# State-space and convolution block with a seven-product squared-ReLU MLP

A Trainium2 kernel in Tile, and a series of changes to it. Each change is traced through the code, then its result is given.

The kernel projects 2048 tokens in four blocks of 512, runs a state-space branch and a gated convolution branch, and stages their results in DRAM tiles `y_d` and `yc_d`. `branch` multiplies both by `w_out` into PSUM and evacuates into `o`, `rows_out` forms the residual rows and their normalised copies in `x1_d` and `hn_d`, and the MLP then works on quarters combined as in Strassen's scheme, seven products per step. For `mm3` each fp32 operand is split into a high and a low F32R part, and three matmuls of the parts are added. `T` and `G` are scheduled in code order while the other engines may be reordered; Tile tracks reads and writes of each tile, inserts the waits and hands out slots at first writes. Pools of the first phase (`act`, `prm`, `ssm`) are followed by `XL`, `XR`, `W`, `L`, `R` and later `U`.

## The inputs

The reference program's inputs, by name, type and shape:

~~~text
x: float32 [1, 2048, 1024]
g_pre_mix: float32 [1, 1024]
w_in: float32 [1, 1024, 2048]
lam_re: float32 [1, 32, 64]
lam_im: float32 [1, 32, 64]
log_dt: float32 [1, 32]
b_re: float32 [1, 32, 64, 16]
b_im: float32 [1, 32, 64, 16]
c_re: float32 [1, 32, 16, 64]
c_im: float32 [1, 32, 16, 64]
d_skip: float32 [1, 32, 16]
w_glu: float32 [1, 512, 512]
conv_w: float32 [1, 3, 512]
g_ssm_out: float32 [1, 512]
g_conv_out: float32 [1, 512]
w_out: float32 [1, 1024, 1024]
g_post_mix: float32 [1, 1024]
g_pre_mlp: float32 [1, 1024]
w_up: float32 [1, 1024, 4096]
w_down: float32 [1, 4096, 1024]
g_post_mlp: float32 [1, 1024]
~~~

## The kernel

This version passes the check below. Parts that the changes do not touch are left out, as marked.

~~~python
import math
from contextlib import ExitStack
from itertools import chain, zip_longest
import concourse.bass as bass
import concourse.tile as tile
from concourse import mybir
from concourse._compat import with_exitstack
from concourse.masks import make_identity
F32 = mybir.dt.float32
F32R = mybir.dt.float32r
BF16 = mybir.dt.bfloat16
I32 = mybir.dt.int32
AF = mybir.ActivationFunctionType
ALU = mybir.AluOpType
PSUM = bass.MemoryType.PSUM
DRAM = bass.MemoryType.DRAM
P = 128
LINE = 16
D = 1024
L = 2048
DM = 512
NG = 32
NS = 64
GH = 16
DFF = 4096
EPS = 1e-6
TC = 8
NCH = L // TC
BLK = 512
HALF = 1024
CB = BLK // TC
MAGIC = 1.5 * 2.0**23
# ... lines 33 to 35 left out
EXP_C = [1.0 / math.factorial(k) for k in range(1, 8)]
SIN_C = [(-1.0) ** k / math.factorial(2 * k + 1) for k in range(1, 7)]
COS_C = [(-1.0) ** k / math.factorial(2 * k) for k in range(1, 8)]
# ... lines 39 to 42 left out
TWO_PI_BELOW = 6.283185
GELU_A = 1.0 / 0.044715
GELU_S = 2.0 * math.sqrt(2.0 / math.pi) * 0.044715
# ... lines 46 to 75 left out
):
    nc = tc.nc
    V, A, G, T = nc.vector, nc.scalar, nc.gpsimd, nc.tensor
    def mm3(ps, lhs, rhs, start, stop):
        (lh, ll), (rh, rl) = lhs, rhs
        T.matmul(ps, lh, rh, start=start, stop=False)
        T.matmul(ps, lh, rl, start=False, stop=False)
        T.matmul(ps, ll, rh, start=False, stop=stop)
    ctx.enter_context(tc.manual_schedule(engines={mybir.EngineType.PE, mybir.EngineType.Pool}))
    const = ctx.enter_context(tc.tile_pool(name="const", bufs=1))
    dram = ctx.enter_context(tc.tile_pool(name="dram", bufs=1, space=DRAM))
    ident = const.tile([P, P], F32, name="ident")
    make_identity(nc, ident)
    ones = const.tile([P, P], F32, name="ones")
    G.memset(ones, 1.0)
    nhalf = const.tile([P, 8], F32, name="nhalf")
    G.memset(nhalf, -0.5)
    gpm = const.tile([P, 8], F32, name="gpm")
    nc.scalar.dma_start(out=gpm, in_=g_pre_mix)
    epsr = const.tile([P, 16], F32, name="epsr")
    A.activation(epsr[:, 0:1], nhalf[:, 0:1], AF.Square)
    rho = const.tile([P, 16], F32, name="rho")
    u_d = [dram.tile([8, P, NCH], F32, name=f"u_d{q}") for q in range(4)]
    y_d = [dram.tile([8, P, NCH], F32, name=f"y_d{q}") for q in range(4)]
    yc_d = [dram.tile([P, L], F32, name=f"yc_d{i}") for i in range(4)]
    x1_d = [dram.tile([P, D], F32, name=f"x1_d{t}") for t in range(16)]
    hn_d = [[dram.tile([P, 4, 512], F32, name=f"hn_d{h}{t}") for t in range(4)] for h in range(2)]
    hs_d = [{j: dram.tile([P, 4, 512], F32, name=f"hs_d{h}{j}") for j in (1, 3, 4, 6, 7)} for h in range(2)]
    hid_d = [{j: [dram.tile([P, 512], F32, name=f"hid_d{h}{j}{q}") for q in range(16)] for j in range(1, 8)}
             for h in range(2)]
    def rstd(dst, src, n, inv, tmp):
        G.tensor_scalar(tmp[:, :n], src, inv, EPS, op0=ALU.mult, op1=ALU.add)
        G.tensor_tensor(dst, tmp[:, :n], nhalf[:, :n], op=ALU.pow)
    pa = ExitStack()
    pl = ExitStack()
    prm = pl.enter_context(tc.tile_pool(name="prm", bufs=1, reuse_waits="tile"))
    ssm = pl.enter_context(tc.tile_pool(name="ssm", bufs=1, reuse_waits="tile"))
    act = pa.enter_context(tc.tile_pool(name="act", bufs=1, side="right", reuse_waits="tile"))
    psA = pa.enter_context(tc.tile_pool(name="psA", bufs=1, space=PSUM))
    def ps_tile(tag, shape=(P, BLK)):
        return psA.tile(list(shape), F32, name=tag, bufs={"mm": 4, "S": 1, "Y": 1, "pr": 2}[tag])
    def wrk():
        return act.tile([P, BLK], F32, name="wrk", bufs=6)
    def raw_tile():
        return act.tile([P, BLK], F32, name="raw", bufs=6)
    xt_v = xt.rearrange("(k p) t -> p k t", p=P)
    xb = {}
    ztail = act.tile([P, 4, 2], F32, name="ztail", bufs=1)
    G.memset(ztail, 0.0)
    rb = act.tile([P, 4, BLK], F32, name="rb", bufs=1)
    sqa = {}
    def load_x_k(blk, k, sums):
        raw = raw_tile()
        nc.sync.dma_start(out=raw, in_=xt_v[:, k, blk * BLK:(blk + 1) * BLK])
        h = act.tile([P, BLK], F32R, name="xh", bufs=16)
        l = act.tile([P, BLK], F32R, name="xl", bufs=16)
        A.activation(h, raw, AF.Copy, scale=gpm[:, k:k + 1])
        V.scalar_tensor_tensor(l, raw, gpm[:, k:k + 1], h.bitcast(F32), op0=ALU.mult, op1=ALU.subtract)
        xb.setdefault(blk, {})[k] = (h, l)
        if sums:
            sum_x_k(blk, k, raw)
        return raw
    def sum_x_k(blk, k, raw):
        if k == 0:
            sqa[blk] = wrk()
            A.activation(sqa[blk], raw, AF.Square)
        else:
            s = wrk()
            A.activation(s, raw, AF.Square)
            (G if blk == 0 else V).tensor_tensor(sqa[blk], sqa[blk], s, op=ALU.add)
    def split(dst_h, dst_l, raw, eng):
        A.activation(dst_h, raw, AF.Copy)
        eng.tensor_tensor(dst_l, raw, dst_h.bitcast(F32), op=ALU.subtract)
    def load_w(src, eng):
        raw = raw_tile()
        nc.sync.dma_start(out=raw, in_=src)
        h = act.tile([P, DM], F32R, name="wh", bufs=8)
        l = act.tile([P, DM], F32R, name="wl", bufs=8)
        split(h, l, raw, eng)
        return h, l
    def load_cv(ct):
        a, b = (load_w(w_cv[ct][:, j, :], V) for j in range(2))
        return [(w[0][:, P * k:P * k + P], w[1][:, P * k:P * k + P]) for w in (a, b) for k in range(4)]
    def proj(ps, w, blk):
        for k in range(8):
            mm3(ps, w[k], xb[blk][k], k == 0, k == 7)
    pss = {}
    def rho_ss(blk):
        p = ps_tile("pr", (P, 4))
        for t in range(4):
            T.matmul(p[:, t:t + 1], sqa[blk][:, t * P:(t + 1) * P], ones[:, 0:1], start=True, stop=True)
        tmp = act.tile([P, 4], F32, name="rtmp", bufs=3)
        V.tensor_scalar(tmp, p, 1.0 / D, EPS, op0=ALU.mult, op1=ALU.add)
        V.tensor_scalar(epsr[:, 4 * blk:4 * blk + 4], tmp, EPS, None, op0=ALU.mult)
        G.tensor_tensor(rho[:, 4 * blk:4 * blk + 4], tmp, nhalf[:, :4], op=ALU.pow)
        rho_dg(blk)
    dgs = {}
    def rho_dg(blk):
        dgs[blk] = []
        for t in range(4):
            dg = act.tile([P, P], F32, name="dg", bufs=4)
            G.tensor_scalar(dg, ident, rho[:, 4 * blk + t:4 * blk + t + 1], 1.0, op0=ALU.mult, op1=ALU.mult)
            dgs[blk].append(dg)
    def rho_bc(blk):
        p = ps_tile("pr")
        for t in range(4):
            T.matmul(p[:, t * P:(t + 1) * P], ones, dgs[blk][t], start=True, stop=True)
        A.activation(rb[:, blk, :], p, AF.Copy)
    def u_out(q, blk, ps):
        ut = wrk().rearrange("p (s c) -> p s c", s=8)
        V.tensor_tensor(ut, ps.rearrange("p (c s) -> p s c", s=8),
                        rb[:, blk, :].rearrange("p (c s) -> p s c", s=8), op=ALU.mult)
        nc.sync.dma_start(out=u_d[q][:, :, blk * CB:(blk + 1) * CB].rearrange("s p c -> p s c"), in_=ut)
    def big():
        return ssm.tile([P, 2, NCH], F32, name="big", bufs=7)
    NP = 48
    def t16(name):
        return prm.tile([P, NP], F32, name=name, tag="pv", bufs=18)
    def tmp16():
        return prm.tile([P, NP], F32, name="ptmp", bufs=8)
    def vexp(dst, src, scale=1.0):
        xs = tmp16()
        V.tensor_scalar(xs, src, scale, 88.7, op0=ALU.mult, op1=ALU.min)
        V.tensor_scalar(xs, xs, -88.0, None, op0=ALU.max)
        k = tmp16()
        V.tensor_scalar(k, xs, 1.0 / math.log(2.0), MAGIC, op0=ALU.mult, op1=ALU.add)
        V.tensor_scalar(k, k, MAGIC, 127.0, op0=ALU.subtract, op1=ALU.min)
        r = tmp16()
        V.scalar_tensor_tensor(r, k, -LN2_HI, xs, op0=ALU.mult, op1=ALU.add)
        V.scalar_tensor_tensor(r, k, -LN2_LO, r, op0=ALU.mult, op1=ALU.add)
        q = tmp16()
        V.tensor_scalar(q, r, EXP_C[6], None, op0=ALU.mult)
        for i in range(5, -1, -1):
            V.scalar_tensor_tensor(q, q, EXP_C[i], r, op0=ALU.add, op1=ALU.mult)
        ki = prm.tile([P, NP], I32, name="ki", bufs=1)
        V.tensor_scalar(ki, k, 127.0, float(2**23), op0=ALU.add, op1=ALU.mult)
        V.scalar_tensor_tensor(dst, q, 1.0, ki.bitcast(F32), op0=ALU.add, op1=ALU.mult)
    pm = {}
    def ssm_params():
        ld = lambda ap, n: cl(ap, n)
        def cl(ap, name, shape=(P, NP)):
            t = prm.tile(list(shape), F32, name=name)
            nc.sync.dma_start(out=t, in_=ap)
            return t
        io = prm.tile([P, 32], F32, name="iota")
# ... lines 221 to 224 left out
        hpi = prm.tile([P, LINE], F32, name="hpi")[:, :1]
        G.memset(hpi, math.pi / 2)
        toep = []
        for i in range(2):
            t = prm.tile([P, 4, P], F32, name=f"toep{i}")
# ... lines 230 to 250 left out
        r8 = prm.tile([P, NP], F32, name="r8")
        vexp(r8, lrdt, 8.0)
        wh = t16("whi")
        V.tensor_scalar(wh.bitcast(I32), w.bitcast(I32), -4096, None, op0=ALU.bitwise_and)
        wl = t16("wlo")
        V.tensor_tensor(wl, w, wh, op=ALU.subtract)
        t1 = t16("t1")
        V.tensor_scalar(t1, wh, INV_C1, None, op0=ALU.mult)
        n1 = tmp16()
        V.tensor_scalar(n1, t1, MAGIC, MAGIC, op0=ALU.add, op1=ALU.subtract)
        f1 = t16("f1")
        V.tensor_tensor(f1, t1, n1, op=ALU.subtract)
# ... lines 263 to 293 left out
        pr = prm.tile([P, NP, 9], F32, name="powr")
        pi = prm.tile([P, NP, 9], F32, name="powi")
# ... lines 296 to 299 left out
        for m in (1, 2, 4):
# ... lines 301 to 304 left out
            ta = ssm.tile([P, NP, 4], F32, name="ta", tag="big", bufs=7)
            tb = ssm.tile([P, NP, 4], F32, name="tb", tag="big", bufs=7)
# ... lines 307 to 309 left out
            ta = ssm.tile([P, NP, 4], F32, name="ta", tag="big", bufs=7)
            tb = ssm.tile([P, NP, 4], F32, name="tb", tag="big", bufs=7)
# ... lines 312 to 338 left out
        Bbr = prm.tile([P, 16, GH], F32, name="bbr")
        Bbi = prm.tile([P, 16, GH], F32, name="bbi")
        Bs = prm.tile([P, NG, GH], F32, name="bs")
        crb = cr_[:, :16].unsqueeze(2).to_broadcast([P, 16, GH])
        cib = ci_[:, :16].unsqueeze(2).to_broadcast([P, 16, GH])
        tA = ssm.tile([P, NG, GH], F32, name="tA", tag="big", bufs=7)
        tB = ssm.tile([P, NG, GH], F32, name="tB", tag="big", bufs=7)
# ... lines 346 to 356 left out
        wr = prm.tile([P, 16, 8], F32, name="pwr")
        wi = prm.tile([P, 16, 8], F32, name="pwi")
# ... lines 359 to 361 left out
        pn = prm.tile([P, NG, 9], F32, name="pown")
# ... lines 363 to 378 left out
        ang = ssm.tile([P, 16, 32], F32, name="ang", tag="big", bufs=7)
        ang2 = ssm.tile([P, 16, 32], F32, name="ang2", tag="big", bufs=7)
        ang3 = ssm.tile([P, 16, 32], F32, name="ang3", tag="big", bufs=7)
# ... lines 382 to 388 left out
        rs_ = prm.tile([P, 16, 32], F32, name="rots")
        rc_ = prm.tile([P, 16, 32], F32, name="rotc")
# ... lines 391 to 394 left out
    def cmul(eng, dst_r, dst_i, ar, ai, br, bi, shape, tag):
        def tmp():
            return ssm.tile(list(shape), F32, name=tag, bufs=2)
        a, b = tmp(), tmp()
        eng.tensor_tensor(a, ar, br, op=ALU.mult)
        eng.tensor_tensor(b, ai, bi, op=ALU.mult)
        eng.tensor_tensor(dst_r, a, b, op=ALU.subtract)
        a, b = tmp(), tmp()
        eng.tensor_tensor(a, ar, bi, op=ALU.mult)
        eng.tensor_tensor(b, ai, br, op=ALU.mult)
        eng.tensor_tensor(dst_i, a, b, op=ALU.add)
    Wt, Ft, Ut, Tp, Xs, rot = {}, {}, {}, {}, {}, {}
    Gt = {}
    def prep_v(j):
        sh = [P, 8, GH]
        g = [ssm.tile(sh, F32, name=f"G{i}", bufs=2) for i in range(2)]
# ... lines 411 to 417 left out
        f = ssm.tile(sh, F32, name="F", bufs=4)
        fa = ssm.tile(sh, F32, name="ftmp", bufs=1)
# ... lines 420 to 425 left out
    def prep_pe(p):
        pt = ps_tile("pr", (P, 4, P))
        W = ssm.tile([P, 4, P], F32, name="W", bufs=2)
# ... lines 429 to 447 left out
    def load_u(p):
        U = ssm.tile([P, 4, NCH], F32, name="U", bufs=2)
        q, g0 = p // 2, 4 * (p % 2)
        uv = u_d[q].rearrange("s (g h) c -> g s h c", h=GH)
        for g in range(4):
            nc.sync.dma_start(out=U[:, g, :], in_=uv[g0 + g])
        Ut[p] = U
    def rotation(j):
        sh = [P, 16, 16]
        t = [ssm.tile(sh, F32, name=f"rot{i}", bufs=2) for i in range(2)]
        lo = lambda n: pm[n][:, j, 0:16].unsqueeze(1).to_broadcast(sh)
        hi = lambda n: pm[n][:, j, 16:32].unsqueeze(2).to_broadcast(sh)
        cmul(G, t[0], t[1], hi("rc"), hi("rs"), lo("rc"), lo("rs"), sh, "rtmp_")
        rot[j] = t
    def ssm_s(j):
        U, W = Ut[j // 2], Wt[j]
        S = ps_tile("S", (P, 2, NCH))
# ... lines 465 to 482 left out
        X = big()
# ... lines 484 to 488 left out
    def ssm_y(j):
        U, toep, X = Ut[j // 2], Tp[j // 2], Xs[j]
        Y = ps_tile("Y", (P, 2, NCH))
# ... lines 492 to 537 left out
    def u3(q):
        for k in range(8):
            mm3(ps3[q], tuple(w[:, q * P:(q + 1) * P] for w in wu[k]), xb[3][k], k == 0, k == 7)
# ... lines 541 to 557 left out
    cwt = const.tile([P, LINE], F32, name="cw")
# ... lines 559 to 564 left out
    next(params)
    u_block(0, False, mm4, [lambda: None, lambda: rho_bc(0), lambda: prep_v(0), lambda: rho_ss(1)])
    next(params, None)
    prep_v(1)
    cvw = {}
    chunk = {}
    def load_chunk(n):
        i = n % 4
        for g, t in enumerate((i, 8 + i, 4 + i)):
            cvw[n, g] = load_cv(t)
    u_block(1, True, mm4, [lambda: None] * 2 + [lambda: rho_bc(1)])
    load_chunk(0)
    prep_pe(0)
# ... lines 578 to 585 left out
    def pool(name, key, **kw):
        sb[key] = pb.enter_context(tc.tile_pool(name=name, bufs=1, reuse_waits="tile", **kw))
    def mid(name, key, **kw):
        sb[key] = pm_.enter_context(tc.tile_pool(name=name, bufs=1, reuse_waits="tile", **kw))
    def open_left():
        pool("xl", "XL")
        pool("sbw", "W")
        mid("sbl", "L")
    def open_right():
        pool("xr", "XR", side="right")
        mid("sbr", "R", side="right")
    def c8(dt=F32R):
        return sb["XL"].tile([P, 4, 512], dt, name="c8", bufs=4)
    def b8(dt=F32R):
        return sb["XR"].tile([P, 4, 512], dt, name="b8", bufs=14)
    def w2a(dt=F32R):
        return sb["W"].tile([P, 512], dt, name="w2a", bufs=8)
    def s2k():
        return sb["L"].tile([P, 512], F32, name="s2k", bufs=9)
    def r4(name):
        return sb["R"].tile([P, D], F32, name=name, bufs=2)
    def small(name, n, bufs=2):
        return sb["R"].tile([P, LINE], F32, name=name, bufs=bufs)[:, :n]
    def split2(h, l, src, eng):
        raw = s2k()
        nc.sync.dma_start(out=raw, in_=src)
        split(h, l, raw, eng)
    def run(*gens):
        for _ in chain(*gens):
            pass
    yr, yhl, mh, mc, sqs = {}, {}, {}, {}, {}
    def yprep(blk):
        hl = [(w2a(), w2a()) for q in range(4)]
        rs = [s2k() for _ in range(4)]
        for q in range(4):
            yr[blk, q] = r = rs[q].rearrange("p (s c) -> p s c", s=8)
            nc.sync.dma_start(out=r, in_=y_d[q][:, :, blk * CB:(blk + 1) * CB].rearrange("s p c -> p s c"))
        yhl[blk] = hl
        yield
        for q in range(4):
            nat = lambda t: t.rearrange("p (c s) -> p s c", s=8)
            (h, l), r = hl[q], yr[blk, q]
            A.activation(nat(h), r, AF.Copy)
            V.tensor_tensor(nat(l), r, nat(h.bitcast(F32)), op=ALU.subtract)
            yield
    def sumsq(blk, br, i, t):
        A.activation(t, t, AF.Square)
        if i == 0:
            sqs[blk, br] = t
        else:
            V.tensor_tensor(sqs[blk, br], sqs[blk, br], t, op=ALU.add)
    def cprep(blk):
        h, l = (b8(), b8()) if blk else (c8(), c8())
        mc[blk] = (h, l)
        raw = {}
        for i in range(-2, 4):
            if i < 2:
                raw[i + 2] = s2k()
                nc.sync.dma_start(out=raw[i + 2], in_=yc_d[i + 2][:, blk * BLK:(blk + 1) * BLK])
                if i < 0:
                    continue
            if i == 0:
                yield
            yc = raw[i]
            A.activation(h[:, i, :], yc, AF.Copy, scale=gcv[:, i:i + 1])
            V.scalar_tensor_tensor(l[:, i, :], yc, gcv[:, i:i + 1], h[:, i, :].bitcast(F32),
                                   op0=ALU.mult, op1=ALU.subtract)
            sumsq(blk, 1, i, yc)
            yield
    events = {}
    for j in range(16):
        g = 1 + round(2.6 * j)
        events.setdefault(g, []).append(("S", j))
        events.setdefault(g + 3, []).insert(0, ("Y", j))
        if j % 2 == 0 and j:
            events.setdefault(max(0, g - 4), []).append(("U", j // 2))
            events.setdefault(g - 2, []).append(("P", j // 2))
    def hook(g):
        for kind, j in events.get(g, ()):
# ... lines 665 to 668 left out
            elif kind == "S":
                ssm_s(j)
                if j + 2 < 16:
                    rotation(j + 2)
                    if j % 2 == 0 and j + 4 < 16:
                        pass
            else:
                ssm_y(j)
                if j + 4 < 16:
                    prep_v(j + 4)
    g = 0
    for n in range(8):
        hf, i = divmod(n, 4)
        for b in range(2):
            blk = 2 * hf + b
# ... lines 684 to 691 left out
            r2 = act.tile([P, BLK], F32, name="r2", bufs=2)
            A.activation(r2, rb[:, blk, :], AF.Square)
            ps = ps_tile("mm")
            proj(ps, cvw[n, 0], blk)
# ... lines 696 to 700 left out
            zz = act.tile([P, BLK + 2], F32, name="zz", bufs=2)
            G.tensor_copy(zz[:, 0:2], ztail[:, i, :])
            V.tensor_tensor(zz[:, 2:], ps, hp, op=ALU.mult)
            G.tensor_copy(ztail[:, i, :], zz[:, BLK:BLK + 2])
            c = wrk()
            A.activation(c, zz[:, 2:], AF.Copy, scale=cw[:, 2, i:i + 1])
            V.scalar_tensor_tensor(c, zz[:, 1:BLK + 1], cw[:, 1, i:i + 1], c, op0=ALU.mult, op1=ALU.add)
            V.scalar_tensor_tensor(c, zz[:, 0:BLK], cw[:, 0, i:i + 1], c, op0=ALU.mult, op1=ALU.add)
# ... lines 709 to 715 left out
            g += 3
            if b == 0 and n + 1 < 8:
                load_chunk(n + 1)
            if n == 3:
# ... lines 720 to 723 left out
    psB = pb.enter_context(tc.tile_pool(name="psB", bufs=1, space=PSUM))
    def pst(tag, shape=(P, BLK)):
        return psB.tile(list(shape), F32, name=tag, bufs={"A": 4, "B": 3, "C": 1}[tag])
    def glu(blk):
# ... lines 728 to 730 left out
        for m in range(4):
            ps = pst("B")
            for k in range(4):
                mm3(ps, (gluh[:, k, m * P:(m + 1) * P], glul[:, k, m * P:(m + 1) * P]),
                    yhl[blk][k], k == 0, k == 3)
            sg = s2k()
            A.activation(sg, ps, AF.Sigmoid)
            V.tensor_tensor(sg.rearrange("p (c s) -> p c s", s=8),
                            yr[blk, m].rearrange("p s c -> p c s"),
                            sg.rearrange("p (c s) -> p c s", s=8), op=ALU.mult)
            A.activation(h[:, m, :], sg, AF.Copy, scale=gss[:, m:m + 1])
            V.scalar_tensor_tensor(l[:, m, :], sg, gss[:, m:m + 1], h[:, m, :].bitcast(F32),
                                   op0=ALU.mult, op1=ALU.subtract)
            if blk == 0:
                sgs.append(sg)
                next(wo_steps)
                if m:
                    next(wo_steps)
            else:
                sumsq(blk, 0, m, sg)
            row_step()
        for m, sg in enumerate(sgs):
            sumsq(blk, 0, m, sg)
    wo = {}
    def load_wo():
        for h in (1, 0):
            for k in range(4 * h, 4 * h + 4):
                wo[k] = b8()
            raw = {}
            for at in range(-4 if h else -2, 4):
                ahead = at + (4 if h else 2)
                if ahead < 4:
                    raw[ahead] = r4("xx" if h and ahead > 1 else "o")
                    k = 4 * h + ahead
                    nc.sync.dma_start(out=raw[ahead], in_=w_out[k * P:(k + 1) * P, :])
                if at < 0:
                    continue
                t = wo[4 * h + at]
                for dh in range(2):
                    split(t[:, 2 * dh, :], t[:, 2 * dh + 1, :], raw[at][:, dh * 512:dh * 512 + 512],
                          G if at % 2 else V)
                    yield
    rrs = {}
    def norms(blk, br):
        pq = pst("C", (P, 4))
        for t in range(4):
            T.matmul(pq[:, t:t + 1], sqs[blk, br][:, t * P:(t + 1) * P], ones[:, 0:1], start=True, stop=True)
        rr = small(f"rr{br}", 4)
        sr = small("sr", 4)
        if br:
            V.scalar_tensor_tensor(sr, pq, 1.0 / DM, epsr[:, 4 * blk:4 * blk + 4], op0=ALU.mult, op1=ALU.add)
        else:
            V.tensor_scalar(sr, pq, 1.0 / DM, EPS, op0=ALU.mult, op1=ALU.add)
        G.tensor_tensor(rr, sr, nhalf[:, :4], op=ALU.pow)
        rrs[blk, br] = rr
    def junk():
        return sb["R"].tile([P, D], BF16, name="junk", bufs=1)
    rowq = []
    def row_step():
        for g in list(rowq):
            if next(g, 0) == 0:
                rowq.remove(g)
    def branch(blk, t, br, o, aside):
        m = (mc if br else mh)[blk]
        pss = []
        for dh in range(2):
            sl = slice(dh * 512, dh * 512 + 512)
            ps = pst("A")
            pss.append((sl, ps))
            for k in range(4):
                w = wo[4 * br + k]
                mm3(ps, tuple(z[:, k, t * P:(t + 1) * P] for z in m),
                    (w[:, 2 * dh, :], w[:, 2 * dh + 1, :]), k == 0, k == 3)
            if t == 0 and dh == 1 - br:
                norms(blk, br)
            if t or dh >= 1 - br:
                for sl, ps in pss:
                    rr = rrs[blk, br][:, t:t + 1]
                    if br:
                        A.activation(o[:, sl], ps, AF.Copy, scale=rr)
                    else:
                        V.scalar_tensor_tensor(o[:, sl], ps, rr, o[:, sl], op0=ALU.mult, op1=ALU.add)
                pss = []
            next(aside, None)
            row_step()
    def rows_out(blk, t, o, xx):
        hf, b = divmod(blk, 2)
        s1 = small("s1", 4)
        A.activation(junk(), o, AF.Square, accum_out=s1[:, 0:1])
        V.tensor_tensor(o, o, gpo, op=ALU.mult)
        yield 1
        rstd(s1[:, 1:2], s1[:, 0:1], 1, 1.0 / D, s1[:, 2:3])
        V.scalar_tensor_tensor(xx, o, s1[:, 1:2], xx, op0=ALU.mult, op1=ALU.add)
        nc.sync.dma_start(out=x1_d[4 * blk + t], in_=xx)
        s3 = small("s3", 4)
        A.activation(junk(), xx, AF.Square, accum_out=s3[:, 0:1])
        V.tensor_tensor(o, xx, gmb, op=ALU.mult)
        yield 1
        rstd(s3[:, 1:2], s3[:, 0:1], 1, 1.0 / D, s3[:, 2:3])
        A.activation(o, o, AF.Copy, scale=s3[:, 1:2])
        dst = hn_d[hf][t].rearrange("p (k b) c -> p k b c", b=2)[:, :, b, :]
        nc.sync.dma_start(out=dst, in_=o.rearrange("p (k c) -> p k c", k=2))
        yield 1
        j = 3 if b else 4
        d = s2k()
        q = [o[:, :512], o[:, 512:]]
        V.tensor_tensor(d, q[1 - b], q[b], op=ALU.subtract)
        nc.sync.dma_start(out=hs_d[hf][j][:, t, :], in_=d)
    def row_in(blk, t, name="xx"):
        xx, tt = r4(name), 4 * blk + t
        nc.sync.dma_start(out=xx, in_=x[tt * P:(tt + 1) * P, :])
        return xx
    def row_done(blk, t, o, xx):
        g = rows_out(blk, t, o, xx)
        next(g)
        rowq.append(g)
    def wout_first(aside):
        os_ = [z.rearrange("p (a b) c -> p a (b c)", b=2)[:, i, :] for z in (b8(F32), b8(F32)) for i in range(2)]
        for t in range(4):
            branch(0, t, 1, os_[t], aside)
        run(aside)
        for t in range(4):
            xx = row_in(0, t, "xx" if t < 2 else "o")
            branch(0, t, 0, os_[t], aside)
            row_done(0, t, os_[t], xx)
    def wout(blk, aside):
        for t in range(4):
            xx, o = row_in(blk, t), r4("o")
            branch(blk, t, 1, o, aside)
            branch(blk, t, 0, o, aside)
            row_done(blk, t, o, xx)
        run(aside)
    ORDER = (5, 2, 4, 3, 1, 7, 6)
    LEFT = {1: ((0, 0), 1, (1, 1)), 2: ((1, 0), 1, (1, 1)), 3: ((0, 0),), 4: ((1, 1),), 5: ((0, 0), 1, (0, 1)),
            6: ((1, 0), -1, (0, 0)), 7: ((0, 1), -1, (1, 1))}
    RIGHT = {1: ((0, 0), 1, (1, 1)), 2: ((0, 0),), 3: ((0, 1), -1, (1, 1)), 4: ((1, 0), -1, (0, 0)), 5: ((1, 1),),
             6: ((0, 0), 1, (0, 1)), 7: ((1, 0), 1, (1, 1))}
    pm_op = {1: ALU.add, -1: ALU.subtract}
    def quarters(hf, t, u):
        nc.sync.dma_start(out=u, in_=hn_d[hf][t])
        return u
    def hsum(hf, t, u):
        for j, to in ((7, 0), (1, 1), (6, 0)):
            (k0, b0), sign, (k1, b1) = RIGHT[j]
            q = u[:, 2 * k0 + b0, :], u[:, 2 * k1 + b1, :]
            V.tensor_tensor(q[to], q[0], q[1], op=pm_op[sign])
            nc.sync.dma_start(out=hs_d[hf][j][:, t, :], in_=q[to])
    def hsums():
        us = []
        for t in range(5):
            if t < 4:
                us.append(quarters(0, t, c8(F32)))
            yield
            if t:
                hsum(0, t - 1, us[t - 1])
                yield
                yield
    X, rows = {}, {}
    def xload(hf, j):
        rows[hf, j] = r = b8(F32)
        if j in hs_d[hf]:
            nc.sync.dma_start(out=r, in_=hs_d[hf][j])
        else:
            ((k, b),) = RIGHT[j]
            for t in range(4):
                nc.sync.dma_start(out=r[:, t, :], in_=hn_d[hf][t][:, 2 * k + b, :])
    def xbuild(hf, j):
        r = rows.pop((hf, j))
        get = c8 if j in ORDER[:2] else b8
        h, l = get(), get()
        X[hf, j] = h, l
        for k in range(4):
            pt = pst("B" if k % 4 else "C")
            for t in range(4):
                T.transpose(pt[:, t * P:(t + 1) * P], r[:, t, k * P:(k + 1) * P], ident)
            A.activation(h[:, k, :], pt, AF.Copy)
            V.tensor_tensor(l[:, k, :], pt, h[:, k, :].bitcast(F32), op=ALU.subtract)
            yield
    wo_steps = load_wo()
    next(wo_steps)
    gss = sb["XR"].tile([P, 24], F32, name="gss", bufs=1)[:, :4]
    nc.sync.dma_start(out=gss, in_=g_ssm)
    gpo = sb["R"].tile([P, D], F32, name="gp", bufs=1)
    nc.sync.dma_start(out=gpo, in_=g_post_mix.partition_broadcast(P))
    gmb = sb["R"].tile([P, D], F32, name="gm", bufs=1)
    nc.sync.dma_start(out=gmb, in_=g_pre_mlp.partition_broadcast(P))
    glu(0)
    NF = DFF // 256
    wraw, W = {}, {}
    def wload(n):
        f = n % NF
        wraw[n] = r = b8(F32)
        for i in range(2):
            nc.sync.dma_start(out=r[:, 2 * i:2 * i + 2, :], in_=w_up[2 * f + i])
    def wprep(n, j, eng=G, tmp=None):
        r = wraw[n]
        q = [r[:, 2 * i + k, :] for i, k in LEFT[j][::2]]
        src = q[0]
        if len(q) > 1:
            src = (tmp or t2)()
            eng.tensor_tensor(src, q[0], q[1], op=pm_op[LEFT[j][1]])
        h, l = (w2a(), w2a()) if j in ORDER[:4] else (w2b(), w2b())
        split(h, l, src, V)
        W[n, j] = h, l
    def first():
        wload(0)
        xload(0, ORDER[0])
        yield
        for i, j in enumerate(ORDER[:2]):
            for n in ORDER[2 * i:2 * i + 2]:
                wprep(0, n, G, s2k)
                yield
            yield from xbuild(0, j)
            xload(0, ORDER[i + 1])
    def both(*gens):
        for _ in zip_longest(*gens):
            yield
    wout_first(both(wo_steps, chain(yprep(1), cprep(1))))
    glu(1)
# ... lines 950 to 958 left out
    def w2b(dt=F32R):
        return sb["U"].tile([P, 512], dt, name="w2b", bufs=8)
    def t2(shape=(P, 512), dt=F32):
        return sb["U"].tile(list(shape), dt, name="t2", bufs=14)
    def square(c):
        A.activation(c, c, AF.Relu)
        A.activation(c, c, AF.Square)
    def product(hf, n, j, st):
        ps = pst("A")
        (wh, wl), (xh, xl) = W.pop((n, j)), X[hf, j]
        for k in range(4):
            sl = slice(k * P, k * P + P)
            mm3(ps, (wh[:, sl], wl[:, sl]), (xh[:, k, :], xl[:, k, :]), k == 0, k == 3)
        if j in (5, 2):
            st["e", j] = e = t2()
            A.activation(e, ps, AF.Copy)
            return
        for c, sign, old in {4: (((1, 0), 1, ("e", 2)), ((0, 0), -1, ("e", 5))),
# ... lines 977 to 986 left out
    def hidden(hf, f, st):
        for j in ORDER:
            q = [st[i, b] for b, i in LEFT[j][::2]]
            src = q[0]
            if len(q) > 1:
                src = t2()
                V.tensor_tensor(src, q[0], q[1], op=pm_op[LEFT[j][1]])
            nc.sync.dma_start(out=hid_d[hf][j][f], in_=src)
    wd = w_down.rearrange("(f i p) d -> f i p d", i=2, p=P)
    DORDER = (1, 3, 4, 5, 7, 2, 6)
    todo = [(j, s) for j in DORDER for s in range(8)]
    opnd = {}
    def dload(j, s):
        sides = []
        for side in range(3):
            if side < 2:
                raws = [[(w2b if side else w2a)(F32)] for _ in range(2)]
                for q in range(2):
                    nc.sync.dma_start(out=raws[q][0], in_=hid_d[side][j][2 * s + q])
            else:
                raws = [[t2() for _ in RIGHT[j][::2]] for _ in range(2)]
                for q in range(2):
                    for r, (i, dh) in zip(raws[q], RIGHT[j][::2]):
                        nc.sync.dma_start(out=r, in_=wd[2 * s + q][i][:, dh * 512:dh * 512 + 512])
            sides.append(raws)
        out_ = []
        for side, raws in enumerate(sides):
            t = b8() if side else c8()
            for q, r in enumerate(raws):
                if len(r) > 1:
                    G.tensor_tensor(r[0], r[0], r[1], op=pm_op[RIGHT[j][1]])
                split(t[:, q, :], t[:, 2 + q, :], r[0], V)
            out_.append(t)
        opnd[j, s] = out_
    xload(0, ORDER[3])
    for j in ORDER[4:]:
        wprep(0, j, V)
    builds = [(0, j) for j in ORDER[2:]]
    for hf in range(2):
        for f in range(NF):
            n = hf * NF + f
            last = hf == 0 and f == NF - 1
            if n + 1 < 2 * NF:
                wload(n + 1)
            if last:
                builds = [(1, j) for j in ORDER]
                xload(*builds[0])
                xload(*builds[1])
            st = {}
            for at, j in enumerate(ORDER):
                product(hf, n, j, st)
                if builds and (at or not last):
                    for _ in xbuild(*builds.pop(0)):
                        pass
                    if len(builds) > 1:
                        xload(*builds[1])
                if n + 1 < 2 * NF:
                    wprep(n + 1, j)
                elif at in (4, 5):
                    dload(*todo[at - 4])
# ... lines 1047 to 1054 left out
    def acc(hf, b, t):
        a = acc8[4 * hf + 2 * b + t // 2].rearrange("p a c -> p (a c)")
        return a[:, D * (t % 2):D * (t % 2) + D]
    def add_out(j, hf, t, ps):
        q = lambda b, dh: acc(hf, b, t)[:, dh * 512:dh * 512 + 512]
        put = lambda b, dh: A.activation(q(b, dh), ps, AF.Copy)
        add = lambda b, dh: V.tensor_tensor(q(b, dh), ps, q(b, dh), op=ALU.add)
        sub = lambda b, dh: V.tensor_tensor(q(b, dh), q(b, dh), ps, op=ALU.subtract)
        if j == 1:
            put(0, 0)
# ... lines 1065 to 1076 left out
        elif j == 2:
            add(1, 0)
            sub(1, 1)
        else:
            add(1, 1)
    def junk2():
        return t2((P, D), BF16)
    def f4():
        return sb["U"].tile([P, 8], F32, name="f4", bufs=20)
    def x1row(tt):
        xx = [t2() for _ in range(2)]
        for c in range(2):
            nc.sync.dma_start(out=xx[c], in_=x1_d[tt][:, c * 512:c * 512 + 512])
        return xx
    COL = [slice(0, 512), slice(512, 1024)]
    def whole(hf, t):
        tt, a = 8 * hf + t, acc(hf, 0, t)
        xx, s1 = x1row(tt), f4()
        A.activation(junk2(), a, AF.Square, accum_out=s1[:, 0:1])
        rstd(s1[:, 1:2], s1[:, 0:1], 1, 1.0 / D, s1[:, 2:3])
        for c, sl in enumerate(COL):
            V.scalar_tensor_tensor(a[:, sl], a[:, sl], s1[:, 1:2], gpl[c], op0=ALU.mult, op1=ALU.mult)
            V.tensor_tensor(xx[c], xx[c], a[:, sl], op=ALU.add)
            nc.sync.dma_start(out=out[tt * P:(tt + 1) * P, sl], in_=xx[c])
    fin = {}
    def first_half(hf, t):
        a, s1 = acc(hf, 1, t), f4()
        fin[hf, t] = s1
        A.activation(junk2()[:, :512], a[:, :512], AF.Square, accum_out=s1[:, 0:1])
        V.tensor_scalar(s1[:, 0:1], s1[:, 0:1], 1.0 / D, EPS, op0=ALU.mult, op1=ALU.add)
        V.tensor_tensor(a[:, :512], a[:, :512], gpl[0], op=ALU.mult)
    ahead = []
    def last_half(hf, t):
        tt, a, s1 = 8 * hf + 4 + t, acc(hf, 1, t), fin[hf, t]
        xx = ahead.pop(0)
        if 4 * hf + t + 4 < 8:
            ahead.append(x1row(8 + tt))
        A.activation(junk2()[:, :512], a[:, 512:], AF.Square, accum_out=s1[:, 1:2])
        g = t2()
        (V if 4 * hf + t == 7 else G).tensor_tensor(g, a[:, 512:], gpl[1], op=ALU.mult)
# ... lines 1117 to 1121 left out
    BANKS = ["A"] * 4 + ["B"] * 3 + ["C"]
# ... lines 1123 to 1128 left out
        def mms(hf, t, s_, q):
            a, b = opnd[j, s_][hf], opnd[j, s_][2]
            sl = slice(t * P, t * P + P)
            mm3(ps[4 * hf + t], (a[:, q, sl], a[:, 2 + q, sl]), (b[:, q, :], b[:, 2 + q, :]),
                s_ == 0 and q == 0, s_ == 7 and q == 1)
# ... lines 1134 to 1161 left out
_ORDER = ["x", "xt", "w_u", "w_cv", "w_glu", "w_out", "w_up", "w_down", "lam_re", "lam_im", "log_dt", "b_re", "b_im",
# ... lines 1163 to 1200 left out
def kernel(**inputs):
# ... lines 1202 to 1206 left out
    for name in _ORDER:
        a = laid[name]
        arrays[f"in_{name}_dram"] = a
        args.append(nc.dram_tensor(f"in_{name}_dram", a.shape, mybir.dt.from_np(a.dtype), kind="ExternalInput").ap())
    args.append(nc.dram_tensor("out_dram", (L, D), F32, kind="ExternalOutput").ap())
# ... lines 1212 to 1216 left out
~~~

## The check

Each version is built for the chip and then run in the instruction-level simulator with its race detector on. The run must end, and the outputs must be finite and agree with the reference within bounds. A version can fail by a data race (a PSUM bank conflict among them), a semaphore race, a deadlock, NaN or inf, wrong values, a read of memory that it has not written, or a refusal by the build. The simulator fills memory that was never written with NaN and refuses most reads of bytes that still belong to an earlier tile. Tile gives a tile its slot at its first write; tiles of one tag take their slots in the order in which the code first writes them, while other ready work may be reordered; a deadlock over slots is found when the kernel is built.

## Change 1, to the kernel above

~~~diff
--- before.py
+++ after.py
@@ -92,9 +92,12 @@
     G.memset(nhalf, -0.5)
     gpm = const.tile([P, 8], F32, name="gpm")
     nc.scalar.dma_start(out=gpm, in_=g_pre_mix)
+    warm = const.tile([P, 1], F32, name="warm")
+    A.activation(warm, nhalf[:, 0:1], AF.Square)
+    rho = const.tile([P, 16], F32, name="rho")
     epsr = const.tile([P, 16], F32, name="epsr")
-    A.activation(epsr[:, 0:1], nhalf[:, 0:1], AF.Square)
-    rho = const.tile([P, 16], F32, name="rho")
+    ztail = const.tile([P, 4, 2], F32, name="ztail")
+    G.memset(ztail, 0.0)
     u_d = [dram.tile([8, P, NCH], F32, name=f"u_d{q}") for q in range(4)]
     y_d = [dram.tile([8, P, NCH], F32, name=f"y_d{q}") for q in range(4)]
     yc_d = [dram.tile([P, L], F32, name=f"yc_d{i}") for i in range(4)]
@@ -120,8 +123,6 @@
         return act.tile([P, BLK], F32, name="raw", bufs=6)
     xt_v = xt.rearrange("(k p) t -> p k t", p=P)
     xb = {}
-    ztail = act.tile([P, 4, 2], F32, name="ztail", bufs=1)
-    G.memset(ztail, 0.0)
     rb = act.tile([P, 4, BLK], F32, name="rb", bufs=1)
     sqa = {}
     def load_x_k(blk, k, sums):
@@ -803,7 +804,7 @@
                     (w[:, 2 * dh, :], w[:, 2 * dh + 1, :]), k == 0, k == 3)
             if t == 0 and dh == 1 - br:
                 norms(blk, br)
-            if t or dh >= 1 - br:
+            if t or dh == 1 - br:
                 for sl, ps in pss:
                     rr = rrs[blk, br][:, t:t + 1]
                     if br:
~~~

The change gives the early `Square` activation its own tile `warm`, allocates `ztail` in `const` instead of `act`, and has `branch` evacuate at `dh == 1 - br` when `t` is zero. Two things are to be checked: whether `ztail` is zeroed before its first read and keeps its tails between blocks, and whether both halves of `o` are written for every `t` and `br`.

`G.memset(ztail, 0.0)` stands directly after the allocation in `const`. In the printed lines of the loop only `G` touches the tile: `G.tensor_copy(zz[:, 0:2], ztail[:, i, :])` reads pair `i`, and `G.tensor_copy(ztail[:, i, :], zz[:, BLK:BLK + 2])` stores the tail for the next block. `G` keeps code order and Tile tracks the accesses, so this place holds.

In `branch` each `dh` appends one entry to `pss`. For `t` of 1 to 3 every entry is evacuated at once. For `t` 0 and `br` 0 the test is true at `dh` 1, with both entries in the list. For `t` 0 and `br` 1 it is true at `dh` 0: columns 0 to 511 are written and the list is emptied. At `dh` 1 the test is `1 == 0`, so the second entry is dropped and this call leaves `o[:, 512:1024]` unwritten.

`wout_first` passes `os_[0]`, rows 0 and 1 of a `b8(F32)` tile, so row 1 stays unwritten. `branch(0, 0, 0, os_[0], aside)` then reads it as the last input of `V.scalar_tensor_tensor`: bytes this tile never wrote.

Verdict: it reads memory that it has not written, or goes out of bounds.

Result: the version read memory that it had not written, or went out of bounds.

~~~text
RuntimeError: Attempt to read data for sbuf tensor b8_4816 (id: 982) accessed memory that's potentially conflicting with
  - wh_4266 (line 153, id: 903)
  - wh_4272 (line 153, id: 906)
~~~

## Change 2, to the kernel above

~~~diff
--- before.py
+++ after.py
@@ -92,9 +92,12 @@
     G.memset(nhalf, -0.5)
     gpm = const.tile([P, 8], F32, name="gpm")
     nc.scalar.dma_start(out=gpm, in_=g_pre_mix)
+    warm = const.tile([P, 1], F32, name="warm")
+    A.activation(warm, nhalf[:, 0:1], AF.Square)
+    rho = const.tile([P, 16], F32, name="rho")
     epsr = const.tile([P, 16], F32, name="epsr")
-    A.activation(epsr[:, 0:1], nhalf[:, 0:1], AF.Square)
-    rho = const.tile([P, 16], F32, name="rho")
+    ztail = const.tile([P, 4, 2], F32, name="ztail")
+    G.memset(ztail, 0.0)
     u_d = [dram.tile([8, P, NCH], F32, name=f"u_d{q}") for q in range(4)]
     y_d = [dram.tile([8, P, NCH], F32, name=f"y_d{q}") for q in range(4)]
     yc_d = [dram.tile([P, L], F32, name=f"yc_d{i}") for i in range(4)]
@@ -803,7 +806,7 @@
                     (w[:, 2 * dh, :], w[:, 2 * dh + 1, :]), k == 0, k == 3)
             if t == 0 and dh == 1 - br:
                 norms(blk, br)
-            if t or dh >= 1 - br:
+            if t or dh == 1 - br:
                 for sl, ps in pss:
                     rr = rrs[blk, br][:, t:t + 1]
                     if br:
~~~

The change adds tiles `warm` and `ztail` in `const`, keeps the later `ztail` of `act`, and has `branch` evacuate at `dh == 1 - br` when `t` is zero. Two things are to be checked: whether every entry of `pss` is evacuated into `o` for each `t` and `br`, and whether all uses of `ztail` refer to one zeroed tile although two carry that name.

For `t` of 1 to 3 the test in `branch` is true at both `dh`, so each entry of `pss` is evacuated as it comes. For `t` 0 and `br` 0 it is true at `dh` 1, and the loop over `pss` handles two entries. For `t` 0 and `br` 1, `1 - br` is 0: at `dh` 0 the first 512 columns of `o` are written and `pss = []` follows. At `dh` 1 the second entry is appended, the test is false, and `branch` returns with `o[:, 512:1024]` unwritten.

The first such call is `branch(0, 0, 1, os_[0], aside)` in `wout_first`, where `os_[0]` is rows 0 and 1 of a fresh `b8(F32)` tile. `branch(0, 0, 0, os_[0], aside)` later adds onto both halves and reads row 1 through `o[:, sl]`, which holds only what an earlier owner of those bytes left.

As for `ztail`, the assignment from `act.tile` rebinds the name before the loop, so both `G.tensor_copy` lines use that one tile, zeroed by its own `G.memset`. The `const` tile is written and has no part in the fault.

Verdict: it reads memory that it has not written, or goes out of bounds.

Result: the version read memory that it had not written, or went out of bounds.

~~~text
RuntimeError: Attempt to read data for sbuf tensor b8_4818 (id: 983) accessed memory that's potentially conflicting with
  - wh_4268 (line 155, id: 904)
  - wh_4274 (line 155, id: 907)
~~~

## Change 3, to the kernel above

~~~diff
--- before.py
+++ after.py
@@ -925,11 +925,11 @@
     def wprep(n, j, eng=G, tmp=None):
         r = wraw[n]
         q = [r[:, 2 * i + k, :] for i, k in LEFT[j][::2]]
+        h, l = (w2a(), w2a()) if j in ORDER[:4] else (w2b(), w2b())
         src = q[0]
         if len(q) > 1:
             src = (tmp or t2)()
             eng.tensor_tensor(src, q[0], q[1], op=pm_op[LEFT[j][1]])
-        h, l = (w2a(), w2a()) if j in ORDER[:4] else (w2b(), w2b())
         split(h, l, src, V)
         W[n, j] = h, l
     def first():
@@ -1020,7 +1020,7 @@
         opnd[j, s] = out_
     xload(0, ORDER[3])
     for j in ORDER[4:]:
-        wprep(0, j, V)
+        wprep(0, j)
     builds = [(0, j) for j in ORDER[2:]]
     for hf in range(2):
         for f in range(NF):
~~~

The change requests `h` and `l` in `wprep` before the sum in `src`, and moves the sums for `ORDER[4:]` ahead of the main loop from `V` to `G`. Two things are to be checked: whether the order of first writes within each tag stays one that its slots can serve, and whether `G`, which is scheduled manually, can run those sums where they now stand in its order.

In `wprep` the tags are `w2a` or `w2b` for `h` and `l`, and `t2` or `s2k` for `src`. A slot is given at the first write, and those writes have not moved: the sum writes `src`, then `split` writes `h` and `l`. Within each tag the sequence is unchanged. In the loop `product` pops `W[n, j]` before `wprep(n + 1, j)`, so `w2a` holds 4 pairs in 8 slots and `w2b` 3 pairs in 8. Each slot waited for is read by matmuls earlier in the code.

`ORDER[4:]` is 1, 7 and 6, and each has two quarters in `LEFT`, so three sums now run on `G`. Their inputs lie in `wraw[0]`, a `b8` tile loaded by `wload(0)`, and their outputs are three `t2` tiles out of 14 slots. All are SBUF operands, so the lack of PSUM access that the Trainium skill's page "GPSIMD Engine Reference" gives for that engine does not matter here.

Each result is read by `A` and `V` in `split`, and no input of the three sums comes from a later `G` instruction. `G` can therefore pass them in code order, with the same add or subtract as before.

Verdict: it passes the check.

Result: the version passed the check.

## Change 4, to the kernel above

~~~diff
--- before.py
+++ after.py
@@ -92,9 +92,12 @@
     G.memset(nhalf, -0.5)
     gpm = const.tile([P, 8], F32, name="gpm")
     nc.scalar.dma_start(out=gpm, in_=g_pre_mix)
+    warm = const.tile([P, 1], F32, name="warm")
+    A.activation(warm, nhalf[:, 0:1], AF.Square)
+    rho = const.tile([P, 16], F32, name="rho")
     epsr = const.tile([P, 16], F32, name="epsr")
-    A.activation(epsr[:, 0:1], nhalf[:, 0:1], AF.Square)
-    rho = const.tile([P, 16], F32, name="rho")
+    ztail = const.tile([P, 4, 2], F32, name="ztail")
+    G.memset(ztail, 0.0)
     u_d = [dram.tile([8, P, NCH], F32, name=f"u_d{q}") for q in range(4)]
     y_d = [dram.tile([8, P, NCH], F32, name=f"y_d{q}") for q in range(4)]
     yc_d = [dram.tile([P, L], F32, name=f"yc_d{i}") for i in range(4)]
@@ -120,8 +123,6 @@
         return act.tile([P, BLK], F32, name="raw", bufs=6)
     xt_v = xt.rearrange("(k p) t -> p k t", p=P)
     xb = {}
-    ztail = act.tile([P, 4, 2], F32, name="ztail", bufs=1)
-    G.memset(ztail, 0.0)
     rb = act.tile([P, 4, BLK], F32, name="rb", bufs=1)
     sqa = {}
     def load_x_k(blk, k, sums):
~~~

The change gives the early `Square` activation its own tile `warm` in place of a column of `epsr`, and allocates and zeroes `ztail` in `const` instead of `act`. Two things are to be checked: whether every column of `epsr` that `norms` reads is written by `rho_ss`, and whether `ztail` is zeroed before its first read and `const` still fits beside the other pools.

`norms(blk, 1)` reads `epsr[:, 4 * blk:4 * blk + 4]`, and `rho_ss(blk)` writes exactly that slice from `tmp`. The same call runs `rho_dg(blk)`, which fills the `dgs[blk]` that `rho_bc(blk)` needs for `rb[:, blk, :]`; the loop reads that row for each `blk` from 0 to 3. Four calls of four columns cover all 16. The removed `Square` had put 0.25 into column 0, which `rho_ss(0)` overwrote, so its value went unused. `warm` is read by nothing.

`G.memset(ztail, 0.0)` follows the allocation, and both loop accesses are `G.tensor_copy`, behind it in the code order of `G`. `const` has one slot for the tile and outlives the loop, so pair `i` stays from block to block.

`ztail` takes 32 bytes per partition and `warm` 32 when padded, while `act` gives 32 back: a net 32. Later the printed tiles of `XL`, `XR`, `W`, `L` and `R` come to about 205 KiB and those of `const` to under 2 KiB, within the 208 KiB that the Trainium skill's page "SBUF — State Buffer" gives as usable.

Verdict: it passes the check.

Result: the version passed the check.

## Change 5, to the kernel above

~~~diff
--- before.py
+++ after.py
@@ -777,11 +777,16 @@
             T.matmul(pq[:, t:t + 1], sqs[blk, br][:, t * P:(t + 1) * P], ones[:, 0:1], start=True, stop=True)
         rr = small(f"rr{br}", 4)
         sr = small("sr", 4)
+        rh = rho[:, 4 * blk:4 * blk + 4]
         if br:
-            V.scalar_tensor_tensor(sr, pq, 1.0 / DM, epsr[:, 4 * blk:4 * blk + 4], op0=ALU.mult, op1=ALU.add)
+            V.tensor_tensor(sr, pq, rh, op=ALU.mult)
+            V.tensor_tensor(sr, sr, rh, op=ALU.mult)
+            V.tensor_scalar(sr, sr, 1.0 / DM, EPS, op0=ALU.mult, op1=ALU.add)
         else:
             V.tensor_scalar(sr, pq, 1.0 / DM, EPS, op0=ALU.mult, op1=ALU.add)
         G.tensor_tensor(rr, sr, nhalf[:, :4], op=ALU.pow)
+        if br:
+            V.tensor_tensor(rr, rr, rh, op=ALU.mult)
         rrs[blk, br] = rr
     def junk():
         return sb["R"].tile([P, D], BF16, name="junk", bufs=1)
~~~

The change makes `norms`, for `br` 1, scale the sums by `rho` twice, add `EPS`, take the power and multiply `rr` by `rho`, instead of adding `epsr`. Two things are to be checked: whether the new `rr` equals the old one given how `rho_ss` forms `rho` and `epsr`, and whether `rho` for each `blk` is written and still intact when `norms` reads it.

`rho_ss` sets `tmp` to the mean square plus `EPS`, `epsr` to `tmp * EPS` and `rho` to `tmp` to the power -0.5. The old `rr` is `(pq / DM + EPS * tmp)` to the power -0.5. The new one is `rho * (pq * rho * rho / DM + EPS)` to the power -0.5; moving `rho` inside the root divides the bracket by `rho` squared, that is multiplies it by `tmp`, and gives the same expression. Only rounding differs. The first `V.tensor_tensor` takes `pq` from PSUM and `rh` from SBUF, and the Trainium skill's page "PSUM — Partial Sum Buffer" allows one tensor input from there.

`rho` is a `const` tile with one slot. `rho_ss(blk)` writes columns `4 * blk` to `4 * blk + 3`, disjoint for the four blocks, and then calls `rho_dg(blk)`, without whose `dgs[blk]` the row `rb[:, blk, :]` used in the loop could not be formed. So each slice exists before `wout_first`, and `rho_dg` and `norms` only read it.

`rr` is published in `rrs` after `V` multiplies it, so Tile makes the readers of `rr` wait for that write, which itself waits for the power on `G`.

Verdict: it passes the check.

Result: the version passed the check.

## Change 6, on top of change 3

~~~diff
--- before.py
+++ after.py
@@ -166,7 +166,6 @@
             T.matmul(p[:, t:t + 1], sqa[blk][:, t * P:(t + 1) * P], ones[:, 0:1], start=True, stop=True)
         tmp = act.tile([P, 4], F32, name="rtmp", bufs=3)
         V.tensor_scalar(tmp, p, 1.0 / D, EPS, op0=ALU.mult, op1=ALU.add)
-        V.tensor_scalar(epsr[:, 4 * blk:4 * blk + 4], tmp, EPS, None, op0=ALU.mult)
         G.tensor_tensor(rho[:, 4 * blk:4 * blk + 4], tmp, nhalf[:, :4], op=ALU.pow)
         rho_dg(blk)
     dgs = {}
@@ -629,7 +628,10 @@
             V.tensor_tensor(nat(l), r, nat(h.bitcast(F32)), op=ALU.subtract)
             yield
     def sumsq(blk, br, i, t):
-        A.activation(t, t, AF.Square)
+        if br:
+            A.activation(t, t, AF.Square)
+        else:
+            G.tensor_tensor(t, t, t, op=ALU.mult)
         if i == 0:
             sqs[blk, br] = t
         else:
~~~

The change removes the write of `epsr` from `rho_ss` and makes `sumsq` square `t` on `G` by multiplication when `br` is 0, keeping the `Square` activation otherwise. Two things are to be checked: whether every column of `epsr` that `norms` reads still holds its intended value, and whether `t` may be overwritten on `G` at that point, with all its earlier readers ordered before.

`epsr` is a `const` tile of 16 columns. In the version it starts from it has two writers: `A.activation(epsr[:, 0:1], nhalf[:, 0:1], AF.Square)`, which fills column 0, and the line in `rho_ss` that filled `epsr[:, 4 * blk:4 * blk + 4]` for each block. The diff deletes the second. What is left covers 1 column of 16, and holds 0.25, the square of -0.5.

`norms` still takes its `br` branch through `V.scalar_tensor_tensor(sr, pq, 1.0 / DM, epsr[:, 4 * blk:4 * blk + 4], op0=ALU.mult, op1=ALU.add)`. The first call comes from `branch(0, 0, 1, os_[0], aside)` in `wout_first`, at `dh` 0, and reads columns 0 to 3. Column 0 is written, columns 1 to 3 never were. That read breaks the check; the 0.25 in column 0, which should be `tmp * EPS`, would be a wrong value by itself in the same instruction.

In `sumsq` with `br` 0, `t` is the `sg` of `glu`, read before by `A` into `h` and by `V` into `l`. Tile orders the in-place product on `G` behind both, and `t * t` is the same square, so that place holds.

Verdict: it reads memory that it has not written, or goes out of bounds.

Result: the version read memory that it had not written, or went out of bounds.

~~~text
RuntimeError: Attempt to read data for sbuf tensor epsr_73 (id: 10) accessed memory that's partially uninitialized
~~~
